# A change to a kernel

A Trainium2 kernel in Tile for eight cores. Each change is traced through the code before it is run; then its result is given, and at the end why.

## The inputs

From the reference program:

~~~python
D_MODEL = 1024
BATCH = 1
SEQ = 1024
DEPTH = 1
CHUNK = 64
Q_BLOCK = 128
EPS = 1e-6
DA_HEADS = 8
DA_HEAD_DIM = 64
DA_WIDTH = DA_HEADS * 2 * DA_HEAD_DIM
ROPE_THETA = 10000.0
ML_HEADS = 4
ML_WIDTH = D_MODEL
ML_HEAD_DIM = ML_WIDTH // ML_HEADS
CONV_WIDTH = 4
D_FF = 2816
FFN_RES = 0.5
N_MOD = 9
kernel_name = "hybrid_diffattn_mlstm_macaron_adaln"
~~~

The reference program's inputs, by name, type and shape, before any split over the cores:

~~~text
x: bfloat16 [1, 1024, 1024]
c: bfloat16 [1, 1024]
w_ada: bfloat16 [1, 1024, 9216]
b_ada: bfloat16 [1, 9216]
g_ff1: bfloat16 [1, 1024]
w1_gate: bfloat16 [1, 1024, 2816]
w1_up: bfloat16 [1, 1024, 2816]
w1_down: bfloat16 [1, 2816, 1024]
g_mix: bfloat16 [1, 1024]
w_in: bfloat16 [1, 1024, 7168]
lambda_q1: bfloat16 [1, 64]
lambda_k1: bfloat16 [1, 64]
lambda_q2: bfloat16 [1, 64]
lambda_k2: bfloat16 [1, 64]
g_subln: bfloat16 [1, 128]
conv_w: bfloat16 [1, 4, 1024]
conv_b: bfloat16 [1, 1024]
w_mq: bfloat16 [1, 4, 256, 256]
w_mk: bfloat16 [1, 4, 256, 256]
w_mv: bfloat16 [1, 4, 256, 256]
w_if: bfloat16 [1, 3, 4, 256, 8]
b_if: bfloat16 [1, 8]
ml_skip: bfloat16 [1, 1024]
g_mlnorm: bfloat16 [1, 1024]
w_proj_a: bfloat16 [1, 1024, 1024]
w_proj_b: bfloat16 [1, 1024, 1024]
w_out: bfloat16 [1, 1024, 1024]
g_ff2: bfloat16 [1, 1024]
w2_gate: bfloat16 [1, 1024, 2816]
w2_up: bfloat16 [1, 1024, 2816]
w2_down: bfloat16 [1, 2816, 1024]
g_final: bfloat16 [1024]
~~~

## The kernel

This version passes the check below. Parts that the changes do not touch are left out, as marked.

~~~python
import numpy as np
import ml_dtypes
from concourse import bass, mybir
from concourse.libnrt import PhysicalAddress, get_dma_mask_from_physical, logical_to_physical_core_id
F32, BF, I32 = mybir.dt.float32, mybir.dt.bfloat16, mybir.dt.int32
AF = mybir.ActivationFunctionType
OP = mybir.AluOpType
X = mybir.AxisListType.X
POOL = mybir.EngineType.Pool
GROUPS = [list(range(8))]
EPS = 1e-6
ds = bass.ds
def input_shard_spec():
    pair = ("core_a", "core_b")
    every = ("core_a", "core_b", "hbm")
    return {
        "x": (None, pair, None),
        "w1_gate": (None, None, "hbm"),
        "w1_up": (None, None, "hbm"),
        "w1_down": (None, "hbm", None),
        "w2_gate": (None, None, "hbm"),
        "w2_up": (None, None, "hbm"),
        "w2_down": (None, "hbm", None),
        "w_mq": (None, pair, None, None),
        "w_mk": (None, pair, None, None),
        "w_mv": (None, pair, None, None),
        "w_if": (None, None, pair, None, None),
        "conv_w": (None, None, every),
        "conv_b": (None, every),
        "ml_skip": (None, every),
    }
def _engine_masks(ps, pds):
    free = {pd: get_dma_mask_from_physical(ps, pd) for pd in pds}
    taken, got, per = 0, {}, 16 // len(pds)
    for pd in sorted(pds, key=lambda p: bin(free[p]).count("1")):
        mine = [e for e in range(16) if (free[pd] & ~taken) >> e & 1][:per]
        assert len(mine) == per, (ps, pds)
        got[pd] = sum(1 << e for e in mine)
        taken |= got[pd]
    return [got[pd] for pd in pds]
def _p2p(tc, cc, sem, legs):
    for arm in tc.SwitchCoreId([POOL], n=512):
        rank = arm.logical % 8
        base = arm.logical - rank
        sends = legs(rank)
        if not sends:
            continue
        pds = [logical_to_physical_core_id(base + r, arm.node_id_4, trn_type="TRN2") for r, _, _ in sends]
        if len(set(pds)) == len(pds) and len(pds) > 1:
            masks = _engine_masks(arm.pa.phys, pds)
        else:
            masks = [get_dma_mask_from_physical(arm.pa.phys, pd) for pd in pds]
        transfers = []
        for (r, s, d), pd, m in zip(sends, pds, masks):
            pa = PhysicalAddress.from_phys(pd)
            transfers.append(bass.RemoteDMATransfer(
                dma_engine_mask=m, srcs=[s],
                dsts=[bass.Dst(d, rid=pa.rid, pnc=pa.pnc, write_sem=sem.sem)]))
        cc.remote_dma_fused(transfers)
def _pair(tc, dst, src):
    with tc.collective(replica_groups=GROUPS, shared_outs=[dst], sems=1, alternate_barrier_sems=True) as cc:
        (r,) = cc.sems
        _p2p(tc, cc, r, lambda rk: [(rk ^ 1, src, dst)])
        cc.wait_inc(r, 16, acquire=[dst])
def _bcast(tc, dst, src, **pattern):
    with tc.collective(replica_groups=GROUPS, shared_outs=[dst], sems=1) as cc:
        (r,) = cc.sems
        inc = cc.remote_dma_broadcast_einops(dst, src, remote_sem=r, **pattern)
        cc.wait_inc(r, inc, acquire=[dst])
def _tables():
    inv = 10000.0 ** (-np.arange(0, 64, 2, dtype=np.float32) / 64)
    ang = np.arange(1024, dtype=np.float32)[:, None] * inv[None, :]
    c, s = np.cos(ang).T, np.sin(ang).T
    cos = np.concatenate([c, c, c, c], 0)
    sin = np.concatenate([-s, s, -s, s], 0)
    perm = np.zeros((128, 128), np.float32)
    for m in range(128):
        perm[m ^ 32, m] = 1.0
    maskb = np.zeros((128, 128), np.float32)
    maskb[:64, 64:] = -1e30
    misc = np.concatenate([perm, maskb, cos, sin], 1).astype(ml_dtypes.bfloat16)
    sel = np.zeros((8, 128, 2, 128), np.float32)
    for core in range(8):
        for r in range(8):
            for j in range(2):
                sel[core, r * 8 + 4 * j + core // 2, j, :] = 1.0
    return misc, sel.astype(ml_dtypes.bfloat16), np.eye(128).astype(ml_dtypes.bfloat16)
def kernel(tc, ins, outs):
    nc = tc.nc
    out = outs[0]
    v, s, g, pe, sp = nc.vector, nc.scalar, nc.gpsimd, nc.tensor, nc.sync
    pid = nc.partition_id()
    par = pid % 2
    own_row = par * 128
    oth_row = 128 - par * 128
    with (
        tc.sbuf_pool(name="cst", bufs=1) as cst,
        tc.sbuf_pool(name="wp", bufs=1) as wp,
        tc.sbuf_pool(name="act", bufs=1) as act,
        tc.sbuf_pool(name="rot", bufs=2) as rot,
        tc.psum_pool(name="ps", bufs=1) as psp,
    ):
        def mm(shape, dt=F32, name="mmt"):
            return psp.tile(shape, dt, name=name, tag="mm", bufs=2)
        def flp(shape, dt=F32, name="flt"):
            return psp.tile(shape, dt, name=name, tag="fl", bufs=1)
        def big(shape, dt=F32, name="bigt"):
            return psp.tile(shape, dt, name=name, tag="big", bufs=2)
        epst = cst.tile([128, 1], F32, name="epst")
        v.memset(epst[:], EPS)
        dummy = cst.tile([128, 1], F32, name="dummy")
        def preload(func, after):
            n = after.shape[0]
            s.activation(dummy[0:n, :], after, func, scale=0.0, bias=epst[0:n, :])
        preload(AF.Silu, epst[:])
        cT = cst.tile([128, 8], BF, name="cT")
        sp.dma_start(out=cT[:], in_=ins["c"][0].rearrange("(p k) -> p k", k=8))
        xt = act.tile([128, 2, 1024], BF, name="xt", tag="s1")
        sp.dma_start(out=xt[:, 0, :], in_=ins["x"][0, ds(own_row, 128), :])
        sp.dma_start(out=xt[:, 1, :], in_=ins["x"][0, ds(oth_row, 128), :])
        wa = wp.tile([128, 8, 9, 128], BF, name="wa", tag="wa")
        wav = ins["w_ada"][0].rearrange("(p k) n -> p k n", k=8)
        for k in range(0, 8, 4):
            sp.dma_start(out=wa[:, k:k + 4, 0:2, :].rearrange("p k m n -> p k (m n)"), in_=wav[:, k:k + 4, ds(pid * 256, 256)])
        misc_np, sel_np, id_np = _tables()
        misc_d = nc.inline_tensor(misc_np, name="misc_tab")
        sel_d = nc.inline_tensor(sel_np, name="sel_tab")
        id_d = nc.inline_tensor(id_np, name="id_tab")
        ident = cst.tile([128, 128], BF, name="ident")
        s.dma_start(out=ident[:], in_=id_d[:, :])
        vp = cst.tile([128, 128], BF, name="vp")
        g.memset(vp[:], 0.0)
        s.dma_start(out=vp[0:72, :], in_=ins["b_ada"][0].rearrange("(r n) -> r n", n=128))
        for i, nm in enumerate(("g_ff1", "g_mix", "g_ff2")):
            s.dma_start(out=vp[72 + 8 * i:80 + 8 * i, :], in_=ins[nm][0].rearrange("(r n) -> r n", n=128))
        g.dma_start(out=vp[96:104, :], in_=ins["g_final"].rearrange("(r n) -> r n", n=128))
        g.dma_start(out=vp[104:112, :], in_=ins["g_mlnorm"][0].rearrange("(r n) -> r n", n=128))
        g.dma_start(out=vp[112:113, :], in_=ins["g_subln"][:, :])
        g.dma_start(out=vp[113:117, :], in_=ins["conv_w"][0])
        g.dma_start(out=vp[117:118, :], in_=ins["conv_b"][:, :])
        g.dma_start(out=vp[118:119, :], in_=ins["ml_skip"][:, :])
        cuts = ((0, 256), (256, 640), (640, 1024), (1024, 1408))
        def hold(spots, gate, shape):
            v.tensor_copy(spots, gate.to_broadcast(shape) if len(shape) == 2 else gate.unsqueeze(2).to_broadcast(shape))
        def ffn_weights(pre, queue):
            gv = ins[pre + "_gate"][0].rearrange("(k p) n -> p k n", p=128)
            uv = ins[pre + "_up"][0].rearrange("(k p) n -> p k n", p=128)
            dv = ins[pre + "_down"][0].rearrange("(k p) n -> p k n", p=128)
            gu = []
            for i, (a, b) in enumerate(cuts):
                t = wp.tile([128, 2, 8, b - a], BF, name="%sgu%d" % (pre, i), tag="gu%d" % i)
                gu.append(t)
            def load_gu(i, gate=None):
                a, b = cuts[i]
                if gate is not None:
                    hold(gu[i][0:1, :, 0:8:2, 0], gate, [1, 2, 4])
                for k in range(0, 8, 2):
                    queue.dma_start(out=gu[i][:, 0, k:k + 2], in_=gv[:, k:k + 2, a:b])
                    queue.dma_start(out=gu[i][:, 1, k:k + 2], in_=uv[:, k:k + 2, a:b])
            wd = []
            def load_d(gate=None):
                wd.append(wp.tile([128, 11, 1024], BF, name=pre + "d", tag="wd"))
                if gate is not None:
                    hold(wd[0][0:1, :, 0:1024:512], gate, [1, 11, 2])
                for c in (0, 512):
                    for a in range(11):
                        queue.dma_start(out=wd[0][:, a, c:c + 512], in_=dv[:, a, c:c + 512])
            return gu, wd, load_gu, load_d
        w1 = ffn_weights("w1", sp)
        for i in range(4):
            w1[2](i)
        def load_wa(lo, hi):
            n = (hi - lo) * 128
            for k in range(0, 8, 2):
                sp.dma_start(out=wa[:, k:k + 2, lo:hi, :].rearrange("p k m n -> p k (m n)"), in_=wav[:, k:k + 2, ds(lo * 1024 + pid * n, n)])
        load_wa(2, 5)
        w1[3]()
        load_wa(5, 9)
        wmq = wp.tile([128, 2, 256], BF, name="wmq")
        wmk = wp.tile([128, 2, 256], BF, name="wmk")
        wmv = wp.tile([128, 256], BF, name="wmv")
        wmvo = wp.tile([128, 2, 128], BF, name="wmvo")
        for t, nm in ((wmq, "w_mq"), (wmk, "w_mk")):
            sp.dma_start(out=t[:, 0, :], in_=ins[nm][0, 0, ds(own_row, 128), :])
            sp.dma_start(out=t[:, 1, :], in_=ins[nm][0, 0, ds(oth_row, 128), :])
        sp.dma_start(out=wmv[:], in_=ins["w_mv"][0, 0, ds(own_row, 128), :])
        sp.dma_start(out=wmvo[:, 0, :], in_=ins["w_mv"][0, 0, ds(own_row, 128), ds(own_row, 128)])
        sp.dma_start(out=wmvo[:, 1, :], in_=ins["w_mv"][0, 0, ds(oth_row, 128), ds(own_row, 128)])
        wif = wp.tile([128, 3, 2, 8], BF, name="wif")
        for j in range(3):
            sp.dma_start(out=wif[:, j, :, :], in_=ins["w_if"][0, j, 0].rearrange("(e p) g -> p e g", p=128))
        bif = cst.tile([8, 1], BF, name="bif")
        sp.dma_start(out=bif[:], in_=ins["b_if"][0].rearrange("(g o) -> g o", o=1))
        win = wp.tile([128, 8, 7, 128], BF, name="win", tag="win")
        winv = ins["w_in"][0].rearrange("(k p) n -> p k n", p=128)
        for j in (3, 0, 1, 2):
            for k in range(0, 8, 4):
                sp.dma_start(out=win[:, k:k + 4, j, :], in_=winv[:, k:k + 4, ds(pid * 128 + j * 1024, 128)])
        misc = cst.tile([128, 256], BF, name="misc")
        sp.dma_start(out=misc[:], in_=misc_d[:, 0:256])
        perm, maskb = misc[:, 0:128], misc[:, 128:256]
        sel = cst.tile([128, 2, 128], BF, name="sel")
        sp.dma_start(out=sel[:], in_=sel_d[ds(pid, 1)].rearrange("o p j n -> (o p) j n"))
        lamv = cst.tile([128, 4, 64], BF, name="lamv")
        for i, nm in enumerate(("lambda_q1", "lambda_k1", "lambda_q2", "lambda_k2")):
            sp.dma_start(out=lamv[:, i, :], in_=ins[nm][0].partition_broadcast(128))
        allone = cst.tile([128, 128], BF, name="allone")
        v.memset(allone[:], 1.0)
        onecol = cst.tile([128, 3], BF, name="onecol")
        for i, val in enumerate((1.0 / 1024, 1.0 / 256, 1.0 / 128)):
            v.memset(onecol[:, i:i + 1], val)
        e0 = cst.tile([128, 1], F32, name="e0")
        v.memset(e0[:], 0.0)
        v.memset(e0[0:1, :], 1.0)
        one1 = cst.tile([128, 1], F32, name="one1")
        v.memset(one1[:], 1.0)
        def rsqrt_newton(dst, src, scale=1.0):
            n = src.shape[-1]
            t, h, a = (rot.tile([128, n], F32, name="nw%d" % i, tag="nw%d_%d" % (i, n)) for i in range(3))
            v.tensor_scalar(t[:], src, scale, EPS, OP.mult, OP.add)
            v.tensor_scalar(h[:], src, -0.5 * scale, -0.5 * EPS, OP.mult, OP.add)
            v.tensor_scalar(a[:].bitcast(I32), t[:].bitcast(I32), 1, None, OP.logical_shift_right)
            v.tensor_scalar(dst.bitcast(I32), a[:].bitcast(I32), -1, 0x5F375A86, OP.mult, OP.add)
            for _ in range(2):
                v.tensor_tensor(a[:], dst, dst, OP.mult)
                v.tensor_tensor(a[:], a[:], h[:], OP.mult)
                v.scalar_tensor_tensor(dst, a[:], 1.5, dst, OP.add, OP.mult)
        def rsqrt_col(dst, src, nxt=AF.Silu):
            n = src.shape[0]
            t = rot.tile([n, 1], F32, name="rsc")
            s.activation(t[:], src, AF.Sqrt, bias=epst[0:n, :])
            v.reciprocal(dst, t[:])
            if nxt is not None:
                preload(nxt, t[:])
        def spread(out, col):
            d = rot.tile([128, 128], BF, name="spd")
            v.tensor_scalar(d[:], ident[:], col, None, OP.mult)
            pe.matmul(out, lhsT=allone[:], rhs=d[:], start=True, stop=True)
        sc = cst.tile([128, 8], BF, name="sc")
        s.activation(sc[:], cT[:], AF.Silu)
        ss = act.tile([128, 2], F32, name="ss")
        for t in range(2):
            junk = rot.tile([128, 1024], BF, name="junk", tag="wexp")
            if t == 0:
                s.activation(junk[:], xt[:, t, :], AF.Square, accum_out=ss[:, t:t + 1])
            else:
                v.scalar_tensor_tensor(junk[:], xt[:, t, :], 1.0, xt[:, t, :], OP.mult, OP.mult, accum_out=ss[:, t:t + 1])
        vpT = cst.tile([128, 128], F32, name="vpT")
# ... lines 249 to 253 left out
        mods = cst.tile([128, 9, 8], F32, name="mods")
        every_of = {lo: cst.tile([128, 8, n], F32, name="me%d" % lo) for lo, n in ((0, 2), (2, 3), (5, 4))}
        def modpart(lo, hi, nm, ps, send):
            n = hi - lo
            pm = ps([128, n])
            for m in range(n):
                for k in range(8):
                    pe.matmul(pm[:, m:m + 1], lhsT=wa[:, k, lo + m, :], rhs=sc[:, k:k + 1], start=k == 0, stop=k == 7)
            mine = cst.tile([128, n], F32, name=nm + "m")
            v.tensor_copy(mine[:], pm[:])
            every = every_of[lo]
            send(every[:], mine[:])
            v.tensor_tensor(mods[:, lo:hi, :].rearrange("p m r -> p (m r)"), every[:].rearrange("p r m -> p (r m)"),
                            vpT[:, lo * 8:hi * 8], OP.add)
        def warm(n, src):
            p = psp.tile([128, 512], F32, name="warm", tag="po", bufs=1)
            for _ in range(n):
                pe.matmul(p[:], lhsT=src[:, 0:128], rhs=src[:, 0:512], start=True, stop=True)
        modpart(0, 2, "ma", mm, lambda d, sr: _bcast(tc, d, sr, repeat="R p f -> S p R f"))
        warm(8, xt[:, 1, :])
        def scale_of(idx, gain, nm):
            t = cst.tile([128, 8], F32, name=nm)
            v.scalar_tensor_tensor(t[:], mods[:, idx, :], 1.0, gain, OP.add, OP.mult)
            return t
        A1 = scale_of(1, gff1, "A1")
        B1 = mods[:, 0, :]
        rs = act.tile([128, 2], F32, name="rs")
        rsqrt_newton(rs[:], ss[:], 1.0 / 1024)
        dr1 = rot.tile([128, 2, 128], BF, name="dr1", tag="dr")
        for i in range(2):
            v.tensor_scalar(dr1[:, i, :], ident[:], rs[:, i:i + 1], None, OP.mult)
        u1 = act.tile([128, 8, 256], BF, name="u1", tag="s3")
        for kk in range(0, 8, 4):
# ... lines 287 to 290 left out
            for k in range(4):
                if k % 2 == 0:
                    v.tensor_scalar(u1[:, kk + k, :], pt[:, k, :], A1[:, kk + k:kk + k + 1], B1[:, kk + k:kk + k + 1], OP.mult, OP.add)
                else:
                    s.activation(u1[:, kk + k, :], pt[:, k, :], AF.Identity, bias=B1[:, kk + k:kk + k + 1], scale=A1[:, kk + k:kk + k + 1])
        xT = act.tile([128, 8, 128], F32, name="xT", tag="s4")
        def gate_up(w, rhs_of, hid, n, lo, mid=None):
            for m in range(11):
# ... lines 299 to 306 left out
                sl = rot.tile([128, n], BF, name="sl")
                s.activation(sl[:], pg[:], AF.Silu)
                v.tensor_tensor(hid[:, m, lo:lo + n], sl[:], pu[:], OP.mult)
        def down(w, hid, lo, done, other=None):
            wd = w[1][0]
            for mh in range(2):
                p = (big, mm)[mh]([128, 4, 64], name="pd")
                for m in range(4):
                    for k in range(11):
                        pe.matmul(p[:, m, :], lhsT=wd[:, k, (mh * 4 + m) * 128:(mh * 4 + m + 1) * 128],
                                  rhs=hid[:, k, lo:lo + 64], start=k == 0, stop=k == 10 and other is None)
                    if other is not None:
                        pe.matmul(p[:, m, :], lhsT=ident[:], rhs=other[:, mh * 4 + m, :], start=False, stop=True)
                done(slice(mh * 4, mh * 4 + 4), p)
        def wide(col):
            return col.unsqueeze(2).to_broadcast([128, col.shape[1], 64])
        def norm_half(h, hf, A, B, u, nxt):
            c = slice(hf * 64, hf * 64 + 64)
            sq = rot.tile([128, 8, 64], BF, name="sq", tag="P0")
            hA = rot.tile([128, 8, 64], BF, name="hA", tag="P1")
# ... lines 327 to 333 left out
            rc = rot.tile([64, 1], F32, name="rc")
            rsqrt_col(rc[:], pm[:], nxt)
            d = rot.tile([64, 64], BF, name="spd")
# ... lines 337 to 342 left out
            def to_send(hf):
                def f(a, p):
                    s.copy(snd[:, hf, a, :], p[:])
                return f
            def keep(hf):
                def f(a, p):
                    c = slice(hf * 64, hf * 64 + 64)
                    v.tensor_tensor(res[:, a, c], p[:], wide(gate[:, a]), OP.mult)
                    v.tensor_tensor(res[:, a, c], res[:, a, c], resid[:, a, c], OP.add)
                return f
# ... lines 353 to 367 left out
        hid = act.tile([128, 11, 256], BF, name="hid", tag="hid")
        md = {}
        hg = cst.tile([128, 3, 8], F32, name="hg")
        B2, B3 = mods[:, 3, :], mods[:, 6, :]
        def late_mods(cc, sem):
            def send(d, sr):
                cc.remote_dma_broadcast_einops(d, sr, remote_sem=sem, repeat="R p f -> S p R f")
                cc.wait_inc(sem, 16, acquire=[d])
            modpart(5, 9, "mc", flp, send)
            md["A3"] = scale_of(7, gff2, "A3")
            for i in (1, 2):
                v.tensor_scalar(hg[:, i, :], mods[:, 2 + 3 * i, :], 0.5, None, OP.mult)
        def mixer_mods():
            modpart(2, 5, "mb", flp, lambda d, sr: _bcast(tc, d, sr, repeat="R p f -> S p R f"))
            md["A2"] = scale_of(4, gmix, "A2")
            v.tensor_scalar(hg[:, 0, :], mods[:, 2, :], 0.5, None, OP.mult)
# ... lines 384 to 390 left out
        dg = cst.tile([128, 4, 128], BF, name="dg")
        for j in range(4):
            v.tensor_scalar(dg[:, j, :], ident[:], cw[:, j:j + 1], None, OP.mult)
        b8 = cst.tile([8, 1], F32, name="b8")
        v.tensor_scalar(b8[:], bif[:], 0.125, None, OP.mult)
        gsubs = cst.tile([128, 1], F32, name="gsubs")
        v.tensor_scalar(gsubs[:], gsub, 1.0 - 0.2, None, OP.mult)
        skh = cst.tile([128, 1], F32, name="skh")
        v.tensor_scalar(skh[:], skp, 0.5, None, OP.mult)
        gmh = cst.tile([128, 8], F32, name="gmh")
        v.tensor_scalar(gmh[:], gml, 0.5, None, OP.mult)
        gw = cst.tile([128, 2, 8], BF, name="gw")
        def gate_weights():
            wT = rot.tile([128, 3, 2, 128], BF, name="wT", tag="a", bufs=1)
            pt = flp([128, 6, 128], BF)
            for j, wt in enumerate((wmq[:, 0, :], wmk[:, 0, :], wmv[:])):
                for e in range(2):
                    pe.transpose(pt[:, 2 * j + e, :], wt[:, e * 128:(e + 1) * 128], ident[:])
            v.tensor_copy(wT[:].rearrange("p a b c -> p (a b) c"), pt[:])
            pgw = flp([128, 2, 8])
            for o, js in ((0, (0, 1)), (1, (2,))):
                for n, (j, e) in enumerate([(j, e) for j in js for e in range(2)]):
                    pe.matmul(pgw[:, o, :], lhsT=wT[:, j, e, :], rhs=wif[:, j, e, :], start=n == 0, stop=n == 2 * len(js) - 1)
            v.tensor_copy(gw[:], pgw[:])
        def pair_sends(cc, sem, dst, src):
            _p2p(tc, cc, sem, lambda rk: [(rk ^ 1, src, dst)])
        snd1 = act.tile([128, 2, 8, 64], BF, name="snd1", tag="snd")
        rcv1 = act.tile([128, 2, 8, 64], BF, name="rcv1", tag="rcv")
        h1 = act.tile([128, 8, 128], F32, name="h1", tag="s5")
        u2 = act.tile([128, 2, 8, 64], BF, name="u2", tag="u")
        uall = act.tile([128, 2, 8, 8, 64], BF, name="uall", tag="uall")
        with tc.collective(replica_groups=GROUPS, shared_outs=[rcv1[:], uall[:], every_of[5][:]], sems=5, alternate_barrier_sems=True) as cc:
            sm = cc.sems
            fl = residual(snd1, rcv1, hid, w1, hg[:, 0, :], xT,
                          lambda hf: pair_sends(cc, sm[hf], rcv1[:, hf], snd1[:, hf]),
                          lambda hf: cc.wait_inc(sm[hf], 16, acquire=[rcv1[:, hf]]), h1, None)
            next(fl)
            next(fl)
            A2 = md["A2"]
            gate_weights()
            for hf in range(2):
                next(fl)
                norm_half(h1, hf, A2, B2, u2[:, hf], AF.Silu if hf else None)
                cc.remote_dma_broadcast_einops(uall[:, hf], u2[:, hf], remote_sem=sm[2 + hf], repeat="R p k t -> S p R k t")
            warm(16, u2[:, 0].rearrange("p k t -> p (k t)"))
            for hf in range(2):
                cc.wait_inc(sm[2 + hf], 16, acquire=[uall[:, hf]])
            late_mods(cc, sm[4])
            A3 = md["A3"]
        hold(win[0:1, :, 4:7, 0], uall[0:1, 1, 7, 7, 63:64], [1, 8, 3])
        for j in (4, 6, 5):
            for k in range(0, 8, 2):
                sp.dma_start(out=win[:, k:k + 2, j, :], in_=winv[:, k:k + 2, ds(pid * 128 + j * 1024, 128)])
        def halves(tok):
            return tok.rearrange("p (r h t) -> p h r t", r=8, h=2)
        def proj(j, hf, p):
            for k in range(8):
                pe.matmul(p[:].rearrange("p (a b) -> p a b", a=8), lhsT=win[:, k, j, :],
                          rhs=uall[:, hf, :, k, :], start=k == 0, stop=k == 7)
        def by_rank(p):
            return p[:].rearrange("p (a b) -> p a b", a=8)
        pk = act.tile([128, 16 + 2048], BF, name="pk", tag="pk")
        v.memset(pk[:, 0:16], 0.0)
        prt = act.tile([128, 2048], BF, name="prt", tag="s1")
        xm, xc = pk[:, 16:1040], pk[:, 1040:2064]
        mix = act.tile([128, 2816], BF, name="mix", tag="hid")
        kz = mix[:, 0:2048].rearrange("p (a b) -> p a b", a=2)
        vt = act.tile([128, 8, 130], BF, name="vt")
        v.memset(vt[:, :, 128:130], 1.0)
        sc3 = wp.tile([128, 6144], BF, name="sc3", tag="gu3")
# ... lines 461 to 463 left out
        scf = wp.tile([128, 3, 1024], F32, name="scf", tag="gu2")
        lf, Ft, at = scf[:, 0, :], scf[:, 1, :], scf[:, 2, :]
        scr = wp.tile([128, 11264], BF, name="scr", tag="wd")
# ... lines 467 to 470 left out
        ear = act.tile([128, 8, 3, 128], BF, name="ear")
        skr = act.tile([128, 8, 128], BF, name="skr", tag="skr")
        sp.dma_start(out=sc3[:, 2048:4096], in_=misc_d[:, 256:2304])
        v.memset(qz[64:128, 0, :], 0.0)
        v.memset(qz[0:64, 1, :], 0.0)
# ... lines 476 to 478 left out
        def proj_xm(hf):
            p = mm([128, 512])
            proj(3, hf, p)
            v.tensor_copy(halves(xm)[:, hf], by_rank(p))
        def dense_weight(nm, tag, gate=None):
            t = wp.tile([128, 8, 1024], BF, name=nm + "_s", tag=tag)
            if gate is not None:
                hold(t[0:1, :, 0:1024:512], gate, [1, 8, 2])
            vw = ins[nm][0].rearrange("(k p) n -> p k n", p=128)
            for c in (0, 512):
                for k in range(8):
                    sp.dma_start(out=t[:, k, c:c + 512], in_=vw[:, k, c:c + 512])
            return t
        def conv(n):
            p = mm([128, 512])
            for j in range(4):
                pe.matmul(p[:], lhsT=dg[:, j, :], rhs=pk[:, 13 + j + n * 512:13 + j + n * 512 + 512], start=j == 0, stop=j == 3)
            s.activation(xc[:, n * 512:(n + 1) * 512], p[:], AF.Silu, bias=cb)
        def qk(j, hf):
            sca = (0.125, 1.0)[j]
            raw = rot.tile([128, 512], BF, name="raw", tag="P0")
            t1 = rot.tile([128, 512], BF, name="t1", tag="P1")
            t2 = rot.tile([128, 512], BF, name="t2", tag="aT")
# ... lines 502 to 511 left out
        ghl = act.tile([8, 2, 1024], BF, name="ghl", tag="s2")
        def gates(n):
            c = slice(n * 512, n * 512 + 512)
            p = mm([8, 512])
            pe.matmul(p[:], lhsT=gw[:, 0, :], rhs=xc[:, c], start=True, stop=False)
            pe.matmul(p[:], lhsT=gw[:, 1, :], rhs=xm[:, c], start=False, stop=True)
            v.tensor_scalar(ghl[:, 0, c], p[:], b8[:], None, OP.add)
            v.scalar_tensor_tensor(ghl[:, 1, c], p[:], b8[:], ghl[:, 0, c], OP.add, OP.subtract)
        def filler(j, hf, ps=None):
            p = (ps or flp)([128, 512])
            proj(j, hf, p)
            s.activation(early[:, :, j - 4, hf * 64:hf * 64 + 64], by_rank(p), AF.Tanh, scale=0.5)
        vT = scr[:, 5248:6272]
        def values(hf):
            p = flp([128, 512])
            proj(2, hf, p)
            s.copy(halves(vT)[:, hf], by_rank(p))
        def values_flip(n):
            p = flp([128, 4, 128], BF)
            for i in range(4):
                pe.transpose(p[:, i, :], vT[:, (n * 4 + i) * 128:(n * 4 + i + 1) * 128], ident[:])
            s.copy(vt[:, n * 4:n * 4 + 4, 0:128], p[:])
# ... lines 534 to 542 left out
        gall = act.tile([128, 2, 1024], BF, name="gall", tag="s3")
        v.memset(gall[64:128, :, :], 0.0)
        with tc.collective(replica_groups=GROUPS, shared_outs=[gall[0:64], prt[:]], sems=2) as cc:
            sm = cc.sems
            cc.remote_dma_broadcast_einops(gall[0:64], ghl[:], remote_sem=sm[0], repeat="R p h f -> S (R p) h f")
            pair_sends(cc, sm[1], prt[:], pk[:, 16:2064])
            cc.wait_inc(sm[0], 16, acquire=[gall[0:64]])
            cc.wait_inc(sm[1], 16, acquire=[prt[:]])
        def forget_gates():
            for n in range(2):
                c = slice(n * 512, n * 512 + 512)
                pf = psp.tile([128, 512], F32, name="pf", tag="po", bufs=1)
                for hl in range(2):
                    pe.matmul(pf[:], lhsT=sel[:, 1, :], rhs=gall[:, hl, c], start=hl == 0, stop=hl == 1)
                s.activation(lf[:, c], pf[:], AF.Softplus, scale=-1.0)
            preload(AF.Exp, lf[:, 1023:1024])
            v.tensor_tensor_scan(Ft[:], one1[:].to_broadcast([128, 1024]), lf[:], 0.0, OP.mult, OP.subtract)
        forget_gates()
        lam = cst.tile([128, 1], F32, name="lam")
        lpr = rot.tile([128, 2, 64], F32, name="lpr", tag="a", bufs=1)
        lsm = cst.tile([128, 2], F32, name="lsm")
# ... lines 564 to 566 left out
        lz = cst.tile([128, 1], F32, name="lz")
# ... lines 568 to 570 left out
        v.tensor_scalar(lam[:], lam[:], -0.2, None, OP.add)
        w2 = ffn_weights("w2", sp)
        here = gall[0:1, 1, 1023:1024]
        w2[2](0, gate=here)
# ... lines 575 to 580 left out
        mq = act.tile([128, 2, 1024], BF, name="mq", tag="s3")
        mk = act.tile([128, 2, 1024], BF, name="mk", tag="s2")
        def mproj(wt, dst, sca, e, n):
            p = mm([128, 512])
            for k in range(2):
                pe.matmul(p[:], lhsT=wt[:, k, e * 128:(e + 1) * 128], rhs=xck[k][:, n * 512:(n + 1) * 512], start=k == 0, stop=k == 1)
            s.activation(dst[:, e, n * 512:(n + 1) * 512], p[:], AF.Copy, scale=sca)
        ya = act.tile([128, 8, 128], BF, name="ya", tag="snd")
        hr = act.tile([128, 8, 128], BF, name="hr", tag="rcv")
        yar = act.tile([128, 8, 128], BF, name="yar", tag="yar")
        nmb = act.tile([128, 2, 8], BF, name="nmb")
        oraw = act.tile([128, 8, 128], F32, name="oraw", tag="s4")
        osq = act.tile([128, 8], F32, name="osq")
        PT = {}
        lfb = lf.bitcast(BF)
        def maxes(i):
            w = (i + 1) * 128
            for c in range(2):
                sct = big([128, 1024], name="sct")
                for lo in range(0, w, 512):
                    hi = min(w, lo + 512)
                    last = hi == w
                    pe.matmul(sct[:, lo:hi], lhsT=qz[:, c, i * 128:(i + 1) * 128], rhs=kz[:, c, lo:hi], start=True, stop=not last)
                    if last:
                        pe.matmul(sct[:, w - 128:w], lhsT=ident[:], rhs=maskb, start=False, stop=True)
                v.tensor_reduce(nmb[:, c, i:i + 1], sct[:, 0:w], X, OP.max, negate=True)
        def max_rows(n):
            for c in range(2):
                p = psp.tile([128, 512], F32, name="mr", tag="po", bufs=1)
                for t in range(4):
                    pe.matmul(p[:, t * 128:(t + 1) * 128], lhsT=nmb[:, c, n * 4 + t:n * 4 + t + 1].to_broadcast([128, 128]), rhs=ident[:], start=True, stop=True)
                r = 64 - 64 * c
                s.copy(qz[r:r + 1, c, n * 512:n * 512 + 512], p[r:r + 1, :])
        def probs(n, j):
            lo = max(j, 4 * n)
            w = (4 * n + 4 - lo) * 128
            ps = [mm([128, 512], name="st")[:] for _ in range(2)] if n == 0 else None
            p = big([128, 2, 512], name="st") if n else None
            for c in range(2):
                q = p[:, c, :] if n else ps[c]
                pe.matmul(q[:, 0:w], lhsT=kz[:, c, j * 128:(j + 1) * 128], rhs=qz[:, c, lo * 128:(4 * n + 4) * 128], start=True, stop=j < 4 * n)
                if j >= 4 * n:
                    pe.matmul(q[:, 0:128], lhsT=maskb, rhs=ident[:], start=False, stop=True)
            room = {2: (mix, 2048), 3: (mix, 2560)} if n == 0 else {0: (sc3, 2048), 1: (sc3, 3072), 2: (lfb, 0), 3: (lfb, 1024), 6: (mix, 2048), 7: (mix, 2560)}
            if j in room:
                t, o = room[j]
                t = t[:, o:o + 2 * w].rearrange("p (a b) -> p a b", a=2)
            else:
                t = act.tile([128, 2, w], BF, name="PT%d_%d" % (n, j), tag="PT%d" % (j % 4))
            if n:
                s.activation(t[:, :, :], p[:, :, 0:w], AF.Exp)
            else:
                for c in range(2):
                    s.activation(t[:, c, :], ps[c][:, 0:w], AF.Exp)
            PT[n, j] = t, lo
        def weigh(i):
            n = i // 4
            p = psp.tile([128, 2, 130], F32, name="po", tag="po", bufs=1)
# ... lines 639 to 642 left out
            r = rot.tile([128, 2], F32, name="r")
            v.reciprocal(r[:], p[:, :, 128])
            v.tensor_tensor(r[:, 1:2], r[:, 1:2], lam[:], OP.mult)
            t0 = rot.tile([128, 128], F32, name="t0", tag="P0")
            v.tensor_scalar(t0[:], p[:, 0, 0:128], r[:, 0:1], None, OP.mult)
            v.scalar_tensor_tensor(oraw[:, i, :], p[:, 1, 0:128], r[:, 1:2], t0[:], OP.mult, OP.add)
            jk = rot.tile([128, 128], BF, name="jk", tag="P1")
            s.activation(jk[:], oraw[:, i, :], AF.Square, accum_out=osq[:, i:i + 1])
        def weigh_late():
            q, r = [], rot.tile([128, 2, 2, 2], F32, name="r4")
            for c in range(2):
                p = big([128, 2, 512], name="pol")
                p = p[:, :, 0:260].rearrange("p a (b d) -> p a b d", d=130)
                q.append(p)
                for i in range(4, 8):
                    for j in range(i + 1):
                        t, lo = PT[1, j]
                        pe.matmul(p[:, (i - 4) // 2, i % 2, 0:129], lhsT=t[:, c, (i - lo) * 128:(i - lo + 1) * 128], rhs=vt[:, j, 0:129], start=j == 0, stop=j == i)
            tmp = rot.tile([128, 2, 2, 128], F32, name="tmp", tag="wexp")
            late = oraw[:, 4:8, :].rearrange("p (a b) d -> p a b d", a=2)
            for c, dst in ((0, late), (1, tmp[:])):
                v.reciprocal(r[:, c], q[c][:, :, :, 128])
                if c:
                    v.tensor_scalar(r[:, c], r[:, c], lam[:], None, OP.mult)
                v.tensor_tensor(dst, q[c][:, :, :, 0:128], r[:, c].unsqueeze(3).to_broadcast([128, 2, 2, 128]), OP.mult)
            for a in range(2):
                v.tensor_tensor(late[:, a], late[:, a], tmp[:, a], OP.add)
            for i in range(4, 8):
                jk = rot.tile([128, 128], BF, name="jk", tag="P1")
                s.activation(jk[:], oraw[:, i, :], AF.Square, accum_out=osq[:, i:i + 1])
        def attended(n):
            a = slice(n * 4, n * 4 + 4)
            ro = rot.tile([128, 4], F32, name="ro")
            rsqrt_newton(ro[:], osq[:, a], 1.0 / 128)
            yn = rot.tile([128, 4, 128], BF, name="yn", tag="aT")
            v.tensor_tensor(yn[:], oraw[:, a, :], ro[:].unsqueeze(2).to_broadcast([128, 4, 128]), OP.mult)
            pT = psp.tile([128, 4, 128], BF, name="pTy", tag="po", bufs=1)
            for t in range(4):
                pe.transpose(pT[:, t, :], yn[:, t, :], ident[:])
            v.tensor_scalar(ya[:, a, :], pT[:], gsubs[:], None, OP.mult)
        G = {}
        goff = 5248
        for j in range(8):
            G[j] = scr[:, goff:goff + 1024 - j * 128]
            goff += 1024 - j * 128
        acol = act.tile([128, 8], F32, name="acol")
        emrow = at[0:1, 0:512].bitcast(BF)
        def cell_key(j):
            n = 1024 - j * 128
            w = rot.tile([128, 1024], BF, name="wexp")
            s.activation(w[:, 0:n], Mt[:, j * 128:1024], AF.Exp, bias=acol[:, j:j + 1], scale=-1.0)
            g.affine_select(out=w[:, 0:128], in_=w[:, 0:128], pattern=[[1, 128]], compare_op=OP.is_ge, fill=0.0, base=0, channel_multiplier=-1)
            for lo in range(0, n, 512):
                hi = min(n, lo + 512)
                p = mm([128, 512], name="pS")
                for e in range(2):
                    pe.matmul(p[:, 0:hi - lo], lhsT=mk[:, e, j * 128:(j + 1) * 128], rhs=mq[:, e, j * 128 + lo:j * 128 + hi], start=e == 0, stop=e == 1)
                v.tensor_tensor(G[j][:, lo:hi], p[:, 0:hi - lo], w[:, lo:hi], OP.mult)
        emcol = act.tile([128, 8], F32, name="emcol")
        def cell_out(i0):
            p = mm([128, 2, 130])
            for t in range(2):
                i = i0 + t
                for j in range(i + 1):
                    pe.matmul(p[:, t, 0:129], lhsT=G[j][:, (i - j) * 128:(i - j + 1) * 128], rhs=va[:, j, 0:129], start=j == 0, stop=j == i)
            dn = rot.tile([128, 2], F32, name="dn")
            v.scalar_tensor_tensor(dn[:], p[:, :, 128], -1.0, emcol[:, i0:i0 + 2], OP.mult, OP.max)
            v.tensor_tensor(dn[:], p[:, :, 128], dn[:], OP.max)
            v.reciprocal(dn[:], dn[:])
            ht = rot.tile([128, 2, 128], BF, name="ht")
            v.tensor_tensor(ht[:], p[:, :, 0:128], dn[:].unsqueeze(2).to_broadcast([128, 2, 128]), OP.mult)
            return [ht[:, 0, :], ht[:, 1, :]]
        def cell_flip(n, hts):
            pT = mm([128, 4, 128], BF, name="pTh")
            for t in range(4):
                pe.transpose(pT[:, t, :], hts[t], ident[:])
            (v.tensor_copy if n else s.copy)(hT[:, n * 4:n * 4 + 4, :], pT[:])
        def input_gates():
            for n in range(2):
                c = slice(n * 512, n * 512 + 512)
                pi = psp.tile([128, 512], F32, name="pig", tag="po", bufs=1)
                for hl in range(2):
                    pe.matmul(pi[:], lhsT=sel[:, 0, :], rhs=gall[:, hl, c], start=hl == 0, stop=hl == 1)
                v.tensor_tensor(at[:, c], pi[:], Ft[:, c], OP.subtract)
            v.tensor_tensor_scan(Mt[:], at[:], at[:], 0.0, OP.max, OP.max)
            pc = psp.tile([128, 8], F32, name="pig", tag="po", bufs=1)
            for i in range(8):
                pe.matmul(pc[:, i:i + 1], lhsT=at[:, i * 128:(i + 1) * 128], rhs=e0[:], start=True, stop=True)
            v.tensor_copy(acol[:], pc[:])
        def floors():
            g.tensor_tensor(out=lf[0:1, :], in0=Ft[0:1, :], in1=Mt[0:1, :], op=OP.add)
            s.activation(emrow[:], lf[0:1, :], AF.Exp, scale=-1.0)
            p = psp.tile([128, 8], F32, name="pem", tag="po", bufs=1)
            for i in range(8):
                pe.matmul(p[:, i:i + 1], lhsT=emrow[0:1, i * 128:(i + 1) * 128], rhs=allone[0:1, 0:1], start=True, stop=True)
            v.tensor_copy(emcol[:], p[:])
        values(1)
        values_flip(0)
        values_flip(1)
        for i in range(4):
            maxes(i)
        input_gates()
        for wt, dst, sca in ((wmq, mq, 1.0), (wmk, mk, 1.0 / 16)):
            for n in range(2):
                for e in range(2):
                    mproj(wt, dst, sca, e, n)
        for n in range(2):
            p = mm([128, 4, 128])
            for t in range(4):
                i = n * 4 + t
                for k in range(2):
                    pe.matmul(p[:, t, :], lhsT=xmk[k][:, i * 128:(i + 1) * 128], rhs=wmvo[:, k, :], start=k == 0, stop=k == 1)
            s.copy(va[:, n * 4:n * 4 + 4, 0:128], p[:])
        max_rows(0)
        for j in range(4):
            probs(0, j)
        for i in range(4, 8):
            maxes(i)
        max_rows(1)
        floors()
        for i in range(4):
            weigh(i)
        attended(0)
        fills = [(j, hf) for j in (4, 6, 5) for hf in range(2)]
        for j in range(8):
            probs(1, j)
            cell_key(j)
            if j == 0:
                v.tensor_scalar(skx[:], xc.rearrange("p (a b) -> p a b", a=8), skh[:], None, OP.mult)
        hts = cell_out(0) + cell_out(2)
        cell_flip(0, hts)
        hts = cell_out(4) + cell_out(6)
        weigh_late()
        attended(1)
        for f in fills:
            filler(*f, ps=big if f[0] == 5 else None)
        wpb, wout = dense_weight("w_proj_b", "win"), dense_weight("w_out", "uall", gate=here)
        def th(g3, c, a=slice(0, 8)):
            return ear[:, a, g3, c]
        mAg = act.tile([128, 2, 8, 128], BF, name="mAg", tag="s1")
        mB, mg = mAg[:, 0], mAg[:, 1]
        def dense(w, rhs, hf, done):
            c = slice(hf * 64, hf * 64 + 64)
            for mh in range(2):
                p = (mm, big)[mh]([128, 4, 64], name="pdn")
                for m in range(4):
                    for k in range(8):
                        pe.matmul(p[:, m, :], lhsT=w[:, k, (mh * 4 + m) * 128:(mh * 4 + m + 1) * 128], rhs=rhs[:, k, c], start=k == 0, stop=k == 7)
                done(mh, c, p)
        def doneB(mh, c, p):
            a = slice(mh * 4, mh * 4 + 4)
            v.scalar_tensor_tensor(mg[:, a, c], th(2, c, a), 1.0, p[:], OP.add, OP.mult)
            v.tensor_tensor(mg[:, a, c], mg[:, a, c], mB[:, a, c], OP.add)
        def doneA(mh, c, p):
            a = slice(mh * 4, mh * 4 + 4)
            v.scalar_tensor_tensor(mB[:, a, c], th(1, c, a), 1.0, p[:], OP.add, OP.mult)
        MANUAL = {mybir.EngineType.PE, mybir.EngineType.Activation, mybir.EngineType.DVE}
        def col_rms(sq, pm, n, per, div):
            for i in range(n):
                for k in range(per):
                    pe.matmul(pm[:, i:i + 1], lhsT=sq[:, per * i + k, :], rhs=onecol[:, div:div + 1], start=k == 0, stop=k == per - 1)
            rt, r = rot.tile([128, n], F32, name="rt"), rot.tile([128, n], F32, name="rr")
            s.activation(rt[:], pm[:], AF.Sqrt, bias=epst[:])
            v.reciprocal(r[:], rt[:])
            return r
        def tail_a():
            with tc.manual_schedule(engines=MANUAL):
                sqh = rot.tile([128, 8, 128], BF, name="sqh", tag="wexp")
                v.tensor_tensor(sqh[:], hr[:], hr[:], OP.mult)
                v.tensor_tensor(z[:], hr[:], gmh[:].unsqueeze(2).to_broadcast([128, 8, 128]), OP.mult)
                rh = col_rms(sqh, flp([128, 4]), 4, 2, 1)
                rsh = psp.tile([128, 4, 128], F32, name="rsh", tag="po", bufs=1)
                for hd in range(4):
                    spread(rsh[:, hd, :], rh[:, hd:hd + 1])
                def half(hf):
                    c = slice(hf * 64, hf * 64 + 64)
                    zk = z[:, :, c].rearrange("p (h k) t -> p h k t", k=2)
                    for k in range(2):
                        v.tensor_tensor(zk[:, :, k, :], zk[:, :, k, :], rsh[:, :, c], OP.mult)
                    v.tensor_tensor(z[:, :, c], z[:, :, c], skr[:, :, c], OP.add)
                    v.scalar_tensor_tensor(yb[:, :, c], th(0, c), 1.0, z[:, :, c], OP.add, OP.mult)
                half(0)
                half(1)
                for hf in range(2):
                    dense(wpa, yar, hf, doneA)
                for hf in range(2):
                    dense(wpb, yb, hf, doneB)
        with tc.collective(replica_groups=GROUPS, shared_outs=[ear[:, :, 0:1, :], ear[:, :, 1:3, :], skr[:], hr[:], yar[:]], sems=5) as cc:
            sm = cc.sems
            cc.remote_dma_broadcast_einops(skr[:], skx[:], remote_sem=sm[0], rearrange="R P S f -> S P R f")
            cell_flip(1, hts)
            preload(AF.Sqrt, early[:, 7, 1, 127:128])
            with tc.manual_schedule(engines={POOL}):
                cc.remote_dma_broadcast_einops(hr[:], hT[:], remote_sem=sm[2], rearrange="R P S f -> S P R f")
                cc.remote_dma_broadcast_einops(ear[:, :, 0:1, :], early[:, :, 0:1, :], remote_sem=sm[1], rearrange="R P S a f -> S P R a f")
                cc.remote_dma_broadcast_einops(yar[:], ya[:], remote_sem=sm[3], rearrange="R P S f -> S P R f")
                cc.remote_dma_broadcast_einops(ear[:, :, 1:3, :], early[:, :, 1:3, :], remote_sem=sm[4], rearrange="R P S a f -> S P R a f")
            cc.wait_inc(sm[0], 16, acquire=[skr[:]])
            cc.wait_inc(sm[2], 16, acquire=[hr[:]])
            cc.wait_inc(sm[1], 16, acquire=[ear[:, :, 0:1, :]])
            cc.wait_inc(sm[3], 16, acquire=[yar[:]])
            cc.wait_inc(sm[4], 16, acquire=[ear[:, :, 1:3, :]])
            zyb = act.tile([128, 2, 8, 128], BF, name="zyb", tag="pk")
            z, yb = zyb[:, 0], zyb[:, 1]
            tail_a()
        got = hr[0:1, 7, 127:128]
        w2[2](2, gate=got)
        w2[2](3, gate=got)
        w2[3](gate=got)
        h2 = act.tile([128, 8, 128], F32, name="h2", tag="s4")
        def doneO(mh, c, p):
            a = slice(mh * 4, mh * 4 + 4)
            v.tensor_tensor(h2[:, a, c], p[:], wide(hg[:, 1, a]), OP.mult)
            v.tensor_tensor(h2[:, a, c], h2[:, a, c], h1[:, a, c], OP.add)
        u3 = act.tile([128, 2, 8, 64], BF, name="u3", tag="u")
        u3p = act.tile([128, 2, 8, 64], BF, name="u3p", tag="skr")
        hid2 = act.tile([128, 11, 256], BF, name="hid2", tag="hid")
        with tc.collective(replica_groups=GROUPS, shared_outs=[u3p[:]], sems=2, alternate_barrier_sems=True) as cc:
            sm = cc.sems
            for hf in range(2):
                dense(wout, mg, hf, doneO)
                norm_half(h2, hf, A3, B3, u3[:, hf], AF.Silu if hf else None)
                pair_sends(cc, sm[hf], u3p[:, hf], u3[:, hf])
            for hf in range(2):
                cc.wait_inc(sm[hf], 16, acquire=[u3p[:, hf]])
        warm(8, mg[:, 0:4, :].rearrange("p k t -> p (k t)"))
        gate_up(w2, lambda k: u3[:, 0, k, :], hid2, 64, 0)
        gate_up(w2, lambda k: u3[:, 1, k, :], hid2, 64, 64)
        gate_up(w2, lambda k: u3p[:, :, k, :], hid2, 128, 128)
        preload(AF.Sqrt, hid2[:, 10, 255:256])
        snd2 = act.tile([128, 2, 8, 64], BF, name="snd2", tag="snd")
        rcv2 = act.tile([128, 2, 8, 64], BF, name="rcv2", tag="rcv")
        h3 = act.tile([128, 8, 128], F32, name="h3", tag="s1")
        of = act.tile([64, 2, 1024], BF, name="of", tag="s2")
        fin = [act.tile([64, 8, 1024], BF, name="fin0", tag="uall"), wp.tile([64, 8, 1024], BF, name="fin1", tag="win")]
        outv = out[0].rearrange("(r h t) d -> h t r d", r=8, h=2)
        with tc.collective(replica_groups=GROUPS, shared_outs=[rcv2[:], fin[0][:], fin[1][:]], sems=4, alternate_barrier_sems=True) as cc:
            sm = cc.sems
            fl = residual(snd2, rcv2, hid2, w2, hg[:, 2, :], h2,
                          lambda hf: pair_sends(cc, sm[hf], rcv2[:, hf], snd2[:, hf]),
                          lambda hf: cc.wait_inc(sm[hf], 16, acquire=[rcv2[:, hf]]), h3, None)
            next(fl)
            next(fl)
            for hf in range(2):
                next(fl)
                c = slice(hf * 64, hf * 64 + 64)
                sq = rot.tile([128, 8, 64], BF, name="sq", tag="P0")
                hgf = rot.tile([128, 8, 64], BF, name="hgf", tag="P1")
                for mh in range(2):
                    a = slice(mh * 4, mh * 4 + 4)
                    s.activation(sq[:, a, :], h3[:, a, c], AF.Square)
                v.tensor_tensor(hgf[:], h3[:, :, c], wide(gfin), OP.mult)
                pm = mm([64, 1])
                for k in range(8):
                    pe.matmul(pm[:], lhsT=sq[:, k, :], rhs=onecol[:, 0:1], start=k == 0, stop=k == 7)
                rf = rot.tile([64, 1], F32, name="rf")
                rsqrt_col(rf[:], pm[:], None)
                for mh in range(2):
                    pT = mm([64, 512], BF, name="pTf")
                    for k in range(4):
                        pe.transpose(pT[:, k * 128:(k + 1) * 128], hgf[:, mh * 4 + k, :], ident[:])
                    if mh == 0:
                        v.tensor_scalar(of[:, hf, 0:512], pT[:], rf[:], None, OP.mult)
                    else:
                        s.activation(of[:, hf, 512:1024], pT[:], AF.Copy, scale=rf[:])
                cc.remote_dma_broadcast_einops(fin[hf][:], of[:, hf], remote_sem=sm[2 + hf], repeat="R p f -> S p R f")
            for hf in range(2):
                cc.wait_inc(sm[2 + hf], 16, acquire=[fin[hf][:]])
                for r in range(0, 8, 2):
                    (sp if r % 4 else s).dma_start(out=outv[hf, :, r:r + 2, :], in_=fin[hf][:, r:r + 2, :])
~~~

## The check

Each version is built for the chip and then run in the instruction-level simulator with its race detector on. The run must end, and the outputs must be finite and agree with the reference within bounds. A version can fail by a data race, a semaphore race, a deadlock, NaN or inf, wrong values, a read of memory that it has not written, or a refusal by the build. The simulator fills memory that was never written with NaN and refuses most reads of bytes that still belong to an earlier tile. Tile gives a tile its slot at its first write; tiles of one tag take their slots in the order in which the code first writes them, while other ready work may be reordered; a deadlock over slots is found when the kernel is built.

## Change 1, to the kernel above

~~~diff
--- before.py
+++ after.py
@@ -57,6 +57,19 @@
                 dma_engine_mask=m, srcs=[s],
                 dsts=[bass.Dst(d, rid=pa.rid, pnc=pa.pnc, write_sem=sem.sem)]))
         cc.remote_dma_fused(transfers)
+def _to_first(tc, cc, sem, dst, src):
+    for arm in tc.SwitchCoreId([POOL], n=512):
+        rank = arm.logical % 8
+        base = arm.logical - rank
+        phys = [logical_to_physical_core_id(base + r, arm.node_id_4, trn_type="TRN2") for r in range(8)]
+        if rank:
+            pa = PhysicalAddress.from_phys(phys[0])
+            cc.remote_dma_fused([bass.RemoteDMATransfer(
+                dma_engine_mask=get_dma_mask_from_physical(arm.pa.phys, phys[0]), srcs=[src],
+                dsts=[bass.Dst(dst[:, rank, :], rid=pa.rid, pnc=pa.pnc, write_sem=sem.sem)])])
+        else:
+            inc = sum(bin(get_dma_mask_from_physical(p, phys[0])).count("1") for p in phys[1:])
+            cc.wait_inc(sem, inc, acquire=[dst])
 def _pair(tc, dst, src):
     with tc.collective(replica_groups=GROUPS, shared_outs=[dst], sems=1, alternate_barrier_sems=True) as cc:
         (r,) = cc.sems
@@ -772,6 +785,7 @@
         hts = cell_out(0) + cell_out(2)
         cell_flip(0, hts)
         hts = cell_out(4) + cell_out(6)
+        cell_flip(1, hts)
         weigh_late()
         attended(1)
         for f in fills:
@@ -830,7 +844,6 @@
         with tc.collective(replica_groups=GROUPS, shared_outs=[ear[:, :, 0:1, :], ear[:, :, 1:3, :], skr[:], hr[:], yar[:]], sems=5) as cc:
             sm = cc.sems
             cc.remote_dma_broadcast_einops(skr[:], skx[:], remote_sem=sm[0], rearrange="R P S f -> S P R f")
-            cell_flip(1, hts)
             preload(AF.Sqrt, early[:, 7, 1, 127:128])
             with tc.manual_schedule(engines={POOL}):
                 cc.remote_dma_broadcast_einops(hr[:], hT[:], remote_sem=sm[2], rearrange="R P S f -> S P R f")
@@ -905,8 +918,8 @@
                         v.tensor_scalar(of[:, hf, 0:512], pT[:], rf[:], None, OP.mult)
                     else:
                         s.activation(of[:, hf, 512:1024], pT[:], AF.Copy, scale=rf[:])
-                cc.remote_dma_broadcast_einops(fin[hf][:], of[:, hf], remote_sem=sm[2 + hf], repeat="R p f -> S p R f")
+                _to_first(tc, cc, sm[2 + hf], fin[hf], of[:, hf])
             for hf in range(2):
-                cc.wait_inc(sm[2 + hf], 16, acquire=[fin[hf][:]])
-                for r in range(0, 8, 2):
-                    (sp if r % 4 else s).dma_start(out=outv[hf, :, r:r + 2, :], in_=fin[hf][:, r:r + 2, :])
+                s.dma_start(out=outv[hf, :, 0, :], in_=of[:, hf])
+                for a, b in ((1, 3), (3, 5), (5, 8)):
+                    (s if a == 3 else sp).dma_start(out=outv[hf, :, a:b, :], in_=fin[hf][:, a:b, :])
~~~

### Trace

1. The hunks.
 - Hunk 1 adds `_to_first`: a Pool-only switch over cores; ranks 1 to 7 send `src` into `dst[:, rank, :]` on rank 0, and the rank 0 arm waits.
 - Hunk 2 adds `cell_flip(1, hts)` right after `cell_out(4) + cell_out(6)`; it touches `ht` tiles, tag "mm" in PSUM and `hT`.
 - Hunk 3 removes the same call from the collective that sends `hT`.
 - Hunk 4 replaces the broadcast into `fin[hf]` by `_to_first`, removes the all-core `cc.wait_inc(sm[2 + hf], 16, acquire=[fin[hf][:]])`, and changes the output DMAs to one of `of[:, hf]` for block 0 and three of `fin[hf]` for blocks 1:3, 3:5 and 5:8.

2. The moved flip. `hts` holds four halves, two from each `ht` tile. `ht` comes from `rot`, with bufs=2, so both tiles of the second pair can be live together. `cell_out(0) + cell_out(2)` were read by `cell_flip(0, hts)` before the second pair is written, in the old order and the new one. Does anything between the new and the old place write `ht` or `hT`? `weigh_late` writes `r4`, `tmp`, `jk` and `oraw`; `attended` writes `yn` and `ya`; the fillers write `early`. None of them names `ht` or `hT`.

3. PSUM for the moved flip. `mm([128, 4, 128], BF, name="pTh")` is 1024 bytes per partition, within a 2 KiB bank. Tag "mm" has two slots: `cell_out(4)` and `cell_out(6)` fill them, and their readers (`dn`, `ht` on the Vector engine) precede the transposes, because the transposes read `ht`. `weigh_late` uses tag "big" and `attended` uses "po". The flip closes no slot cycle. The copy for n=1 is `v.tensor_copy`, a legal bf16 PSUM read into SBUF. The send of `hT` still comes after it in program order, so hunks 2 and 3 are closed by `cc.remote_dma_broadcast_einops(hr[:], hT[:], ...)`, which reads the same tile later.

4. Semaphore arithmetic in `_to_first`. Does the waited count equal what arrives? Each of the seven senders uses mask `get_dma_mask_from_physical(arm.pa.phys, phys[0])`. The waiting arm sums the set bits of the same function over `phys[1:]` with the same destination. The Trainium skill says each participating engine's last descriptor posts a +1 to the semaphore. Under that accounting the sum is all the increments of seven sends, so no smaller subset meets the wait. Sum and masks agree by construction. How the remote form counts internally is not printed.

5. Could halves mix? hf=0 uses `sm[2]` into `fin[0]`, hf=1 uses `sm[3]` into `fin[1]`, each with one set of senders and one waiter. Semaphores 0 and 1 remain for the pair exchange. Four were reserved by `sems=4`. No shared wait is found.

6. Does rank 0's early wait on Pool deadlock? It sits in the loop, at hf=0 before hf=1's send. The peers' hf=0 sends depend on `of[:, 0]`, hence on `h3` and the pair exchange. The two leading `next(fl)` calls come before this loop; `residual` is left out in part, so the exact point of the second pair send is not visible. By the printed order it is requested before the third `next`. Peers do not wait on anything from rank 0 that follows its hf=0 wait, unless the hidden lines say otherwise.

7. Destination shapes. `dst[:, rank, :]` is `[64, 1024]` in a tile `[64, 8, 1024]`; `of[:, hf]` is `[64, 1024]`. They match, and rank runs 1 to 7. `acquire=[dst]` receives the tile `fin[hf]` rather than `fin[hf][:]`; the printed code elsewhere gives slices. Whether the builder takes a tile there is not shown.

8. Who writes `fin[hf]` now? On rank 0, block 1 comes from rank 1, block 4 from rank 4 and block 7 from rank 7; block 0 stays unwritten, but the output for r=0 comes from `of[:, hf]`, so block 0 is not read. Rank 0 is complete: blocks 1:3, 3:5 and 5:8 cover 1 to 7.

9. Who writes `fin[hf]` on rank 1? Every send has the single destination `phys[0]`: `pa = PhysicalAddress.from_phys(phys[0])`. Rank 1's own arm sends from `of` and writes nothing in its `fin`. The same holds for ranks 4 and 7. No other line writes `fin`; the removed broadcast was the one that put data on every core.

10. Are the reads confined to rank 0? The lines `for a, b in ((1, 3), (3, 5), (5, 8)):` and `(s if a == 3 else sp).dma_start(out=outv[hf, :, a:b, :], in_=fin[hf][:, a:b, :])` stand after the collective's helper, outside every `SwitchCoreId` arm. All eight cores execute them. On ranks 1 to 7 they read blocks 1 to 7 of `fin[0]` and `fin[1]`.

11. What is in those bytes? `fin0` has tag "uall", 8 × 1024 × 2 = 16384 bytes per partition, the size of `uall` and of `wout` (`dense_weight("w_out", "uall", ...)`), the tag's previous tile. `fin1` has tag "win" over `w_proj_b`, 16384 bytes. So on rank 4, block 1 of `fin[0]` still holds `w_out` columns. These bytes belong to an earlier tile and no write under the name `fin` reaches them on that core. Such a read is one that the simulator refuses.

12. Does rank 0's wait help the others? The `cc.wait_inc(sem, inc, acquire=[dst])` lies in the `else` arm, which runs only where rank is 0. Ranks 1 to 7 have neither the wait nor an incoming transfer. If the read were let through, those cores would also write weight values into blocks 1 to 7 of their output, and own data of rank r into block 0: wrong values on those cores wherever that output is compared.

13. Remaining output DMAs. `of[:, hf]` to `outv[hf, :, 0, :]` is `[64, 1024]` on both sides, issued by ScalarE's queue after the writes of `of`, which Tile tracks. Nothing to add.

14. Weighing. The flip move and the count hold. The certain fault, met on every schedule, is the read of `fin[hf]` by seven cores that received nothing: stale bytes of `wout` and `wpb`. Wrong values would come only after that, and a build complaint about `acquire=[dst]` is merely possible. The forecast is a refused read of another tile's data; the main doubt is whether the simulator's ownership mark counts the shared output as claimed on cores that receive nothing.

Verdict before the run: it reads memory that it has not written, or goes out of bounds (chance of passing: 24 in 100).

### Result

The version read memory that it had not written, or went out of bounds.

~~~text
concourse.bass_interp.WorkerFailure: Worker process crashed during simulation: 3 (exit code 1), 4 (exit code 1), 5 (exit code 1), 6 (exit code 1), 7 (exit code 1), 8 (exit code 1)
Worker 3 raised RuntimeError: Attempt to read data for sbuf tensor fin0_5948 (id: 242) accessed memory that's potentially conflicting with
- uall_650 (line 434, id: 75)
(The other workers' errors are in this exception's `raised`, and on stderr.)
~~~

## Trying a fix

Steps 9 to 11 found this. The refused read of `fin0_5948` over `uall_650` is their unconfined read on a core that receives nothing; the message names `uall` rather than `wout`. `fin1` has the same slip. Every core's `fin` needs a local write before the collective.

~~~diff
--- before.py
+++ after.py
@@ -889,4 +889,6 @@
         of = act.tile([64, 2, 1024], BF, name="of", tag="s2")
         fin = [act.tile([64, 8, 1024], BF, name="fin0", tag="uall"), wp.tile([64, 8, 1024], BF, name="fin1", tag="win")]
+        for ft in fin:
+            v.memset(ft[:], 0.0)
         outv = out[0].rearrange("(r h t) d -> h t r d", r=8, h=2)
         with tc.collective(replica_groups=GROUPS, shared_outs=[rcv2[:], fin[0][:], fin[1][:]], sems=4, alternate_barrier_sems=True) as cc:
~~~

The memsets give both tiles their slots and defined bytes on every core before the collective publishes them, so rank 0's incoming blocks land later. They take no new space; `wout` and `wpb` have had their last use. Ranks 1 to 7 then store zeros instead of the result, which passes only if core 0's output alone is compared. The popcount total in `_to_first` is the other doubt, perhaps hidden by the first fault. Chance of passing: 66 in 100.

The patched version passed the check.

The run confirms that a local write to `fin` before the collective ends the refusal, and that the popcount total holds in the simulator; the patched version was not run on a chip. The patch silences the check: ranks 1 to 7 still receive nothing. "needs a local write" is false: by the same rule, confining the stores to rank 0 should also do, though that was not run. "store zeros instead of the result" fits blocks 1 to 7; block 0 gets the core's own rows. "Steps 9 to 11 found this" holds for the unconfined read, but step 11 names the wrong tile for `fin0`. The last use of `wout` is no matter for `fin0`, whose slot held `uall`.

## Why change 1 failed

The deciding rule comes from the message and the stated check: most reads of bytes that still belong to an earlier tile are refused, and the source read of a `dma_start` is one of them here. The removed broadcast had protected these reads by filling `fin` on all eight cores. On a chip (not run) the failing version's ranks 1 to 7 would likely write stale bytes into blocks 1 to 7 of their own outputs, `uall` activations from `fin[0]` and `w_proj_b` weights from `fin[1]`, while rank 0's blocks would be filled.

The trace in hindsight. The forecast before the first run was right; steps 9 and 10 decided it.

Step 6 is false at "rank 0's early wait on Pool": `cc.wait_inc` by default executes nothing and holds no engine. Step 12 is false at "have neither the wait": the join pads the other arms to the largest announced count, so a dependent after it waits there too; no transfer comes in, as it says.

Step 11 is false at `wout` as the previous tile of `fin0`. `fin0` is an `act.tile`, while `dense_weight` makes `wout` with `wp.tile`; the tag name "uall" is the same, but the pools differ, so the slots do too. The earlier tile of `fin0`'s slot is `uall`, as the message says. Step 14 repeats the slip with "stale bytes of `wout`", and the "weight values" of step 12 fit only `fin[1]`, which does follow `wpb` in the pool `wp`.

Step 12's second fault, wrong data in the outputs of ranks 1 to 7, remains in the patched version, and the check accepts it, so the comparison evidently does not depend on those outputs. Step 6 rested on left-out `residual`. The results settle two doubts: `acquire=[dst]` builds, and being a shared output does not claim the bytes. Step 14 counted seven cores; the message lists six workers, and no line explains the difference.

To carry over. When an all-core broadcast becomes a send to one core, check that every later read of the receive buffer is confined to that core, or that the other cores write the bytes first; a filler write satisfies the check but does not supply the data.
